# A change to a kernel

A Trainium2 kernel in raw Bass for eight cores. Each change is traced through the code before it is run; then its result is given, and at the end why.

## The inputs

From the reference program:

~~~python
D_MODEL = 1024
BATCH = 1
SEQ = 2048
DEPTH = 1
CHUNK = 64
HEAD_DIM = 64
RMS_EPS = 1e-6
NEG_INF = -1e30
A_HEADS = 8
A_WIDTH = A_HEADS * HEAD_DIM
A_LEFT_CHUNKS = 8
A_BAND = (A_LEFT_CHUNKS + 1) * CHUNK
REL_CLIP = 256
REL_TABLE = 2 * REL_CLIP + 1
B_Q_HEADS = 8
B_KV_HEADS = 2
B_GROUP = B_Q_HEADS // B_KV_HEADS
B_WIDTH = B_Q_HEADS * HEAD_DIM
B_KV_WIDTH = B_KV_HEADS * HEAD_DIM
B_WINDOW = 128
B_WINDOW_CHUNKS = B_WINDOW // CHUNK
B_BAND = B_WINDOW_CHUNKS * CHUNK
N_BRANCHES = 2
IN_WIDTHS = (A_WIDTH, A_WIDTH, A_WIDTH, A_WIDTH,
             B_WIDTH, B_KV_WIDTH, B_KV_WIDTH, B_WIDTH,
             N_BRANCHES * D_MODEL)
IN_COLS = int(sum(IN_WIDTHS))
IN_SPLITS = [int(v) for v in np.cumsum(IN_WIDTHS)[:-1]]
ATTN_SCALE = HEAD_DIM ** -0.5
kernel_name = "hybrid_chunked_relbias_swa_sink_gated"
_drawn_inputs = setup_inputs
def setup_inputs(seed: int = 0) -> dict:
    key = jax.random.key(seed)
    ks = jax.random.split(key, 10)
    f32 = jnp.float32
    x = jax.random.normal(ks[0], (BATCH, SEQ, D_MODEL), f32)
    g_pre = 1.0 + 0.05 * jax.random.normal(ks[1], (DEPTH, D_MODEL), f32)
    w_in = jax.random.normal(ks[2], (DEPTH, D_MODEL, IN_COLS), f32) * D_MODEL ** -0.5
    rel_bias = 0.1 * jax.random.normal(ks[3], (DEPTH, A_HEADS, REL_TABLE), f32)
    sinks = 0.5 * jax.random.normal(ks[4], (DEPTH, B_Q_HEADS), f32)
    w_branch_a = jax.random.normal(ks[5], (DEPTH, A_WIDTH, D_MODEL), f32) * A_WIDTH ** -0.5
    w_branch_b = jax.random.normal(ks[6], (DEPTH, B_WIDTH, D_MODEL), f32) * B_WIDTH ** -0.5
    w_out = jax.random.normal(ks[7], (DEPTH, D_MODEL, D_MODEL), f32) * D_MODEL ** -0.5
    g_post = 1.0 + 0.05 * jax.random.normal(ks[8], (DEPTH, D_MODEL), f32)
    return {"x": x, "g_pre": g_pre, "w_in": w_in, "rel_bias": rel_bias, "sinks": sinks,
            "w_branch_a": w_branch_a, "w_branch_b": w_branch_b, "w_out": w_out,
            "g_post": g_post}
def setup_inputs(seed=0):
    import zlib
    import numpy as np
    out = dict(_drawn_inputs(seed))
    spreads = {}
    factors = {'rel_bias': 2.778, 'sinks': 4.803}
    for name, (base, spread) in spreads.items():
        noise = np.random.default_rng([zlib.crc32(name.encode()), seed]).standard_normal(out[name].shape)
        drawn = base * np.exp(spread * noise) if base else spread * noise
        out[name] = __import__('jax').numpy.asarray(drawn.astype(out[name].dtype))
    for name, factor in factors.items():
        out[name] = (out[name] * factor).astype(out[name].dtype)
    return out
~~~

## The kernel

This version passes the check below. Parts that the changes do not touch are left out, as marked.

~~~python
from contextlib import ExitStack
import concourse.bass as bass
from concourse import mybir
F32 = mybir.dt.float32
F32R = mybir.dt.float32r
BF16 = mybir.dt.bfloat16
ALU = mybir.AluOpType
ACT = mybir.ActivationFunctionType
AX = mybir.AxisListType
NCORES = 8
P = 128
D = 1024
KT = D // P
HD = 64
CHUNK = 64
NH = 8
HP = NH // 2
SEQ = 2048
OWN = SEQ // NCORES
WARM, FILL = 10, 2
HALO = 512
SLAB = HALO + OWN
HALF_SLAB = SLAB // 2
TO, TH, TS = OWN // P, HALO // P, SLAB // P
A_TILES = 5
A_KEYS = A_TILES * P
B_KEYS = 3 * CHUNK
B_SLAB = CHUNK + OWN
REL = 513
REL_ROW = A_KEYS + P
REL_NEAR = REL_ROW - (A_KEYS - 1 - REL // 2)
EPS = 1e-6
STORES = (slice(0, 384), slice(384, 768), slice(768, D))
MASKED = -1e30
FAR = 1e33
MOVED = (1, 3)
STEPS = TO * HP
HALF = D // 2
G_GROUPS = 4
UNIT = 1024
U_VA, U_KB, U_VB, U_KA, U_G, U_M, U_O, UNITS = 0, 4, 5, 6, 26, 42, 50, 58
U_Q = (10, 13, 16, 19)
U_Z = ((12, 15, 18, 21), (22, 23, 24, 25))
SLOTS, RAW_SLOTS = 3, 6
O_ORDER = [(0, 0), (0, 1), (1, 0), (1, 1), (0, 2), (0, 3), (1, 2), (1, 3)]
BANK_COLS = 6
BANK_KB, BANK_VB = 6, 7
BANK_KA = (0, 2, 4, 6)
BANK_Q = (0, 1, 2, 3)
BANK_Z = (6, 4)
BANK_WARM = 7
BANK_G = 6
BANK_PT = (4, 5)
Y0 = 2 * P
def build_program(nc):
    def dram(name, shape, kind="ExternalInput"):
        return nc.dram_tensor(name, shape, F32, kind=kind).ap()
# ... lines 58 to 66 left out
    with ExitStack() as ctx:
        def sb(name, shape, dt=F32):
            at = -(-nc.sbuf_base // 32) * 32
            return ctx.enter_context(nc.sbuf_tensor(name, shape, dt)), at
        def over(name, shape, at, dt=F32):
            return nc.alloc_sbuf_tensor_at(name, shape, dt, offset=at)
        def sem(name):
            return ctx.enter_context(nc.semaphore(name))
        act_hi, _ = sb("act_hi", [P, KT, SLAB], F32R)
        act_lo, _ = sb("act_lo", [P, KT, SLAB], F32R)
        q_hi, q_lo = [a[:, :, 0:HALO].rearrange("p (i j) (b n) -> p i j b n", j=2, b=2) for a in (act_hi, act_lo)]
        mT_hi, mT_lo = act_hi[:, :, 0:OWN], act_lo[:, :, 0:OWN]
        xt, xt_at = sb("xt_raw", [P, KT, SLAB])
        gates = over("gates", [P, TO, G_GROUPS, HALF], xt_at)
        z = over("z", [P, TO, 2, HALF], xt_at + TO * G_GROUPS * HALF * 4)
        k_a, k_a_at = sb("k_a", [P, NH, SLAB], F32R)
        x_sq = over("x_sq", [P, TS, D], k_a_at)
        k_b, _ = sb("k_b", [P, 2, B_SLAB], F32R)
        v_a, v_a_at = sb("v_a", [P, TS, NH * HD])
        m = over("m", [P, TO, D], v_a_at)
        v_b, _ = sb("v_b", [P, TO, 2 * HD])
        v_bh, _ = sb("v_bh", [P, TO, 2 * HD])
        bias, bias_at = sb("bias", [P, NH, A_KEYS])
        kept, _ = sb("kept", [P, NH, len(MOVED), P])
# ... lines 91 to 93 left out
        dist, _ = sb("dist", [P, TO, B_KEYS], BF16)
        pa, pa_at = sb("pa", [P, 2, 2, A_KEYS])
# ... lines 96 to 98 left out
        rstd_cols = over("rstd_cols", [P, SLAB], pb_at)
        side = over("side", [P, TO, HALF], pa_at)
        squares_o = over("squares_o", [P, HALF], pa_at + TO * HALF * 4)
        y, _ = sb("y", [P, 2, P])
        yT_hi, yT_at = sb("yT_hi", [P, KT, OWN], F32R)
        yT_lo, _ = sb("yT_lo", [P, KT, OWN], F32R)
        rel_raw = over("rel_raw", [NH, REL], yT_at)
        rel_row = over("rel_row", [NH, REL_ROW], yT_at + 4 * 520)
        w_raw, _ = sb("w_raw", [P, RAW_SLOTS, UNIT])
        w_hi, _ = sb("w_hi", [P, SLOTS, UNIT], F32R)
        w_lo, _ = sb("w_lo", [P, SLOTS, UNIT], F32R)
        ident, _ = sb("ident", [P, P])
        ones, _ = sb("ones", [P, P])
        small, _ = sb("small_sb", [P, KT + NH + TH + 1])
# ... lines 113 to 116 left out
        nsink, _ = sb("nsink", [P, 2, HP])
        rmax, _ = sb("rmax", [P, 6])
        nmax, _ = sb("nmax", [P, 4])
        rsum, _ = sb("rsum", [P, 2, 4])
        rinv, _ = sb("rinv", [P, 4])
        esink, _ = sb("esink", [P, 2])
        mhalf, _ = sb("mhalf", [P, TS])
        ssx, _ = sb("ssx", [P, TS])
        var, _ = sb("var", [P, TS])
        r0, _ = sb("r0", [P, TS])
        r1, _ = sb("r1", [P, TS])
        rstd, _ = sb("rstd", [P, TS])
        hrstd, _ = sb("hrstd", [P, TO])
        ssq, _ = sb("ssq", [P, 2, TO])
        rstd_o, _ = sb("rstd_o", [P, TO])
        ps = ctx.enter_context(nc.psum_tensor("ps", [P, 8, 512], F32))
        scores = [ps[:, 2 * j:2 * j + 2, :].rearrange("p b n -> p (b n)") for j in range(2)]
        SC_A, SC_B = P, P + A_KEYS
        def as_f32(ap):
            return ap.bitcast(F32)
        def b_thirds(par):
            return pb[:, par, :, :].rearrange("p j n -> p (j n)").rearrange("p (a n) -> p a n", n=P)
        def bank_cols(bank, n):
            return ps[:, bank:bank + 2, :].rearrange("p b n -> p (b n)")[:, 0:n]
        raw_full = [sem(f"raw_full{i}") for i in range(RAW_SLOTS)]
        first_full, first_hi, first_lo = sem("first_full"), sem("first_hi"), sem("first_lo")
        hi_ready, lo_ready, unit_done = sem("hi_ready"), sem("lo_ready"), sem("unit_done")
# ... lines 144 to 156 left out
            sem("va_act"), sem("va_dve"), sem("vb_staged"), sem("vb_turned"), sem("vb_read")
        k_scaled, k_hi, k_done = sem("k_scaled"), sem("k_hi"), sem("k_done")
        q_scaled, q_split, q_done = sem("q_scaled"), sem("q_split"), sem("q_done")
        z_tanh, z_done, gate_read = sem("z_tanh"), sem("z_done"), sem("gate_read")
        qk_done, biased_b, scores_read = sem("qk_done"), sem("biased_b"), sem("scores_read")
        part_max, joint_max = sem("part_max"), sem("joint_max")
        nmax_a, max_b, nmax_b, sink_arg = sem("nmax_a"), sem("max_b"), sem("nmax_b"), sem("sink_arg")
        exp_a, exp_b, exp_sink = sem("exp_a"), sem("exp_b"), sem("exp_sink")
        sum_b, inv_raw, inv_ready = sem("sum_b"), sem("inv_raw"), sem("inv_ready")
        turn = [sem(f"turn{i}") for i in range(4)]
        pt_ready = [sem(f"pt_ready{i}") for i in range(4)]
        pv_done, y_ready, yt_done, yt_hi, yt_read = \
            sem("pv_done"), sem("y_ready"), sem("yt_done"), sem("yt_hi"), sem("yt_read")
        merge_a, merge_b, m_ready, mt_done, mt_hi, mt_lo = \
            [sem(n) for n in ("merge_a", "merge_b", "m_ready", "mt_done", "mt_hi", "mt_lo")]
        row_done, out_sq, weighed, sq_sum, var_o, pow_o, newton_o, added = \
            [sem(n) for n in ("row_done", "out_sq", "weighed", "sq_sum", "var_o", "pow_o", "newton_o", "added")]
        tail_full, stored = sem("tail_full"), sem("stored")
        BIAS_OPS = len(MOVED) + TH + 2
# ... lines 176 to 178 left out
            def load_w(u):
                if u >= RAW_SLOTS:
                    sp.wait_ge(lo_ready, u - RAW_SLOTS + 1)
                sp.dma_start(w_raw[:, u % RAW_SLOTS, :], w_in[u]).then_inc(raw_full[u % RAW_SLOTS], 16)
            def load_x(k):
                sp.dma_start(xt[:, k, :], xt_in[k]).then_inc(x_full[k], 16)
            def halves(region):
                flat = region.rearrange("p n -> (p n)").rearrange("(i p n) -> i p n", i=2, p=P)
                return flat[0], flat[1]
# ... lines 188 to 256 left out
        def _(act):
            def split_hi(u):
                act.wait_ge(raw_full[u % RAW_SLOTS], 16 * (u // RAW_SLOTS + 1))
                if u >= SLOTS:
                    act.wait_ge(unit_done, u - SLOTS + 1)
                act.activation(w_hi[:, u % SLOTS, :], w_raw[:, u % RAW_SLOTS, :], ACT.Copy).then_inc(hi_ready, 1)
            def x_high(k, cols=slice(0, SLAB)):
                act.activation(act_hi[:, k, cols], xt[:, k, cols], ACT.Copy, scale=gpre[:, k:k + 1]).then_inc(x_hi, 1)
            def x_square(tile):
                act.wait_ge(rows_full[tile], 16)
                act.activation(x_sq[:, tile, :], x_sq[:, tile, :], ACT.Square,
                               accum_out=ssx[:, tile:tile + 1]).then_inc(x_squared, 1)
            def k_high(n, dst, src):
                act.wait_ge(k_scaled, n + 1)
                for j in range(2):
                    act.activation(dst(j)[0:HD], src[HD * j:HD * j + HD], ACT.Copy).then_inc(k_hi, 1)
            def v_b_rows():
                act.wait_ge(vb_turned, 1)
                act.wait_ge(consts, 3)
                turned = ps[:, BANK_VB, 0:3 * P].rearrange("p (a n) -> p a n", n=P)
                act.activation(v_b[:, :, :], turned[:, 1:3, :], ACT.Copy).then_inc(vb_read, 1)
                for t in range(TO):
                    for j in range(2):
                        act.activation(v_bh[HD * j:HD * j + HD, t, HD * j:HD * j + HD],
                                       turned[HD * t:HD * t + HD, t, HD * j:HD * j + HD], ACT.Copy).then_inc(vb_read, 1)
            def q_high(hp):
                act.wait_ge(q_scaled, hp + 1)
                src = ps[:, BANK_Q[hp], :].rearrange("p (b n) -> p b n", b=2)
                for j in range(2):
                    for half in range(2):
                        act.activation(q_hi[HD * half:HD * half + HD, hp, j, :, :], src[HD * j:HD * j + HD],
                                       ACT.Copy).then_inc(q_split, 1)
            def z_half(br):
                act.wait_ge(unit_done, U_Z[br][-1] + 1)
                for t in range(TO):
                    act.activation(z[:, t, br, :], ps[:, BANK_Z[br] + t, :], ACT.Tanh, scale=hrstd[:, t:t + 1]).then_inc(z_tanh, 1)
            def gate_half(g):
                act.wait_ge(unit_done, U_G + 4 * g + 4)
                for t in range(TO):
                    act.activation(gates[:, t, g, :], ps[:, BANK_G + t, :], ACT.Tanh, scale=hrstd[:, t:t + 1]).then_inc(gate_read, 1)
            def exps(s):
                par = s % 2
                act.wait_ge(nmax_a, s + 1)
                for j in range(2):
                    act.activation(pa[:, par, j, :], pa[:, par, j, :], ACT.Exp, bias=nmax[:, j:j + 1],
                                   accum_out=rsum[:, par, j:j + 1]).then_inc(exp_a, 1)
                act.wait_ge(nmax_b, s + 1)
                for j in range(2):
                    act.activation(pb[:, par, j, :], pb[:, par, j, :], ACT.Exp, bias=nmax[:, 2 + j:3 + j],
                                   accum_out=rsum[:, par, 2 + j:3 + j]).then_inc(exp_b, 1)
                act.wait_ge(sink_arg, s + 1)
                act.activation(esink[:, :], esink[:, :], ACT.Exp).then_inc(exp_sink, 1)
            def p_turned(s):
                for j in range(2):
                    act.wait_ge(turn[j], s + 1)
                    act.activation(pa[:, s % 2, j, 0:4 * P], ps[:, BANK_PT[j], :], ACT.Copy).then_inc(pt_ready[j], 1)
            def y_high(s):
                hp, t = divmod(s, TO)
                act.wait_ge(yt_done, s + 1)
                act.activation(yT_hi[:, hp::HP, t * P:t * P + P],
                               ps[:, BANK_PT[0], 0:Y0].rearrange("p (b n) -> p b n", b=2), ACT.Copy).then_inc(yt_hi, 1)
            def m_high(c):
                for i in range(2):
                    act.wait_ge(mt_done, 2 * c + i + 1)
                    act.activation(mT_hi[:, 4 * c + 2 * i:4 * c + 2 * i + 2, :],
                                   ps[:, 4 * c + i, :].rearrange("p (k n) -> p k n", k=2), ACT.Copy).then_inc(mt_hi, 1)
            def square(n):
                t, h = divmod(n, 2)
                act.wait_ge(row_done, n + 1)
                if n:
                    act.wait_ge(out_sq, n)
                else:
                    act.wait_ge(m_ready, 2 * TO)
                act.activation(squares_o[:, :], ps[:, 2 * h + t, :], ACT.Square,
                               accum_out=ssq[:, h, t:t + 1]).then_inc(out_sq, 1)
# ... lines 332 to 374 left out
            for u in range(U_Q[0], U_G - 1):
                split_hi(u + 3)
                for hp in range(HP):
                    if u == U_Q[hp] + 1:
                        q_high(hp)
                if u == U_Z[0][-1]:
                    z_half(0)
            exps(0)
            z_half(1)
            for i in range(STEPS):
                if i < STEPS - 1:
                    split_hi(U_G + 2 * i + 2)
# ... lines 387 to 410 left out
        def _(dve):
            def split_lo(u):
                dve.wait_ge(hi_ready, u)
                dve.tensor_tensor(w_lo[:, u % SLOTS, :], w_raw[:, u % RAW_SLOTS, :], as_f32(w_hi[:, u % SLOTS, :]),
                                  ALU.subtract).then_inc(lo_ready, 1)
# ... lines 416 to 425 left out
            def x_low(k):
                dve.wait_ge(x_hi, k + 2)
                dve.scalar_tensor_tensor(out=act_lo[:, k, :], in0=xt[:, k, :], scalar=gpre[:, k:k + 1],
                                         in1=as_f32(act_hi[:, k, :]), op0=ALU.mult, op1=ALU.subtract).then_inc(x_lo, 1)
            def refine(done, n, guess, v, dst):
                t = r1[:, 0:guess.shape[1]]
                dve.scalar_tensor_tensor(out=t, in0=guess, scalar=-0.5, in1=guess, op0=ALU.mult, op1=ALU.mult).then_inc(done, 1)
                dve.wait_ge(done, n + 1)
                dve.tensor_tensor(t, t, v, ALU.mult).then_inc(done, 1)
                dve.wait_ge(done, n + 2)
                dve.scalar_tensor_tensor(out=dst, in0=t, scalar=1.5, in1=guess, op0=ALU.add, op1=ALU.mult).then_inc(done, 1)
                dve.wait_ge(done, n + 3)
            def k_scale(n, cols, c0):
                dve.tensor_tensor(cols, cols, rstd_cols[:, c0:SLAB], ALU.mult).then_inc(k_scaled, 1)
            def k_low(n, dst, src):
                dve.wait_ge(k_hi, 2 * n + 2)
                for j in range(2):
                    o = dve.tensor_tensor(dst(j)[HD:P], src[HD * j:HD * j + HD], as_f32(dst(j)[0:HD]), ALU.subtract)
                o.then_inc(k_done, 1)
            def q_scale(hp):
                cols = ps[:, BANK_Q[hp], :].rearrange("p (b n) -> p b n", b=2)
                dve.wait_ge(unit_done, U_Q[hp] + 2)
                dve.scalar_tensor_tensor(out=cols, in0=cols, scalar=HD ** -0.5,
                                         in1=rstd_cols[:, HALO:SLAB].unsqueeze(1).broadcast_to([P, 2, OWN]),
                                         op0=ALU.mult, op1=ALU.mult).then_inc(q_scaled, 1)
            def q_low(hp):
                src = ps[:, BANK_Q[hp], :].rearrange("p (b n) -> p b n", b=2)
                dve.wait_ge(q_split, 4 * hp + 4)
                for j in range(2):
                    for half in range(2):
                        at = slice(HD * half, HD * half + HD)
                        o = dve.tensor_tensor(q_lo[at, hp, j, :, :], src[HD * j:HD * j + HD],
                                              as_f32(q_hi[at, hp, j, :, :]), ALU.subtract)
                o.then_inc(q_done, 1)
            def z_gate(br):
                for t in range(TO):
                    dve.wait_ge(z_tanh, 2 * br + t + 1)
                    dve.scalar_tensor_tensor(out=z[:, t, br, :], in0=z[:, t, br, :], scalar=1.0,
                                             in1=ps[:, BANK_Z[br] + t, :], op0=ALU.add, op1=ALU.mult).then_inc(z_done, 1)
            def a_tiles(cols):
                return cols.rearrange("p (a n) -> p a n", n=P)
            def softmax_args(s):
                hp, t = divmod(s, TO)
                par = s % 2
                dve.wait_ge(qk_done, s + 1)
                for j in range(2):
                    slope = 2.0 ** (-8.0 / NH * (hp + HP * j + 1))
                    for at, lo, hi in ([(0, 0, B_KEYS)] if j else [(0, CHUNK, B_KEYS), (P, 0, CHUNK)]):
                        o = dve.scalar_tensor_tensor(out=pb[:, par, j, at:at + hi - lo], in0=dist[:, t, lo:hi],
                                                     scalar=-slope, in1=scores[j][:, SC_B + lo:SC_B + hi],
                                                     op0=ALU.mult, op1=ALU.add)
                    o.then_inc(biased_b, 1)
                if t:
                    for j in range(2):
                        dve.tensor_tensor_reduce(a_tiles(pa[:, par, j, :])[:, 0::2, :], a_tiles(scores[j][:, SC_A:SC_A + A_KEYS])[:, 0::2, :],
                                                 a_tiles(bias[:, 2 * hp + j, :])[:, 0::2, :], 1.0, -3e38,
                                                 ALU.add, ALU.max, rmax[:, j:j + 1]).then_inc(part_max, 1)
                        dve.tensor_tensor_reduce(a_tiles(pa[:, par, j, :])[:, 1::2, :], a_tiles(scores[j][:, SC_A:SC_A + A_KEYS])[:, 1::2, :],
                                                 kept[:, 2 * hp + j, :, :], 1.0, -3e38,
                                                 ALU.add, ALU.max, rmax[:, 4 + j:5 + j]).then_inc(scores_read, 1)
                    dve.wait_ge(part_max, 2 * hp + 2)
                    dve.wait_ge(scores_read, 2 * s + 2)
                    dve.tensor_tensor(rmax[:, 0:2], rmax[:, 0:2], rmax[:, 4:6], ALU.max).then_inc(joint_max, 1)
                    dve.wait_ge(joint_max, hp + 1)
                else:
                    for j in range(2):
                        dve.tensor_tensor_reduce(pa[:, par, j, :], scores[j][:, SC_A:SC_A + A_KEYS],
                                                 bias[:, 2 * hp + j, :], 1.0, -3e38,
                                                 ALU.add, ALU.max, rmax[:, j:j + 1]).then_inc(scores_read, 1)
                    dve.wait_ge(scores_read, 2 * s + 2)
                dve.tensor_scalar(nmax[:, 0:2], rmax[:, 0:2], -1.0, None, ALU.mult).then_inc(nmax_a, 1)
                dve.wait_ge(biased_b, 2 * s + 2)
                dve.tensor_reduce(rmax[:, 2:4], pb[:, par, :, :], AX.X, ALU.max).then_inc(max_b, 1)
                dve.wait_ge(max_b, s + 1)
                dve.scalar_tensor_tensor(out=nmax[:, 2:4], in0=rmax[:, 2:4], scalar=-1.0, in1=nsink[:, :, hp],
                                         op0=ALU.mult, op1=ALU.min).then_inc(nmax_b, 1)
                dve.wait_ge(nmax_b, s + 1)
                dve.tensor_tensor(esink[:, :], sink[:, :, hp], nmax[:, 2:4], ALU.add).then_inc(sink_arg, 1)
            def inverse(s):
                t = par = s % TO
                dve.wait_ge(exp_sink, s + 1)
                dve.tensor_tensor(rsum[:, par, 2:4], rsum[:, par, 2:4], esink[:, :], ALU.add).then_inc(sum_b, 1)
                dve.wait_ge(sum_b, s + 1)
                dve.reciprocal(rinv[:, :], rsum[:, par, :]).then_inc(inv_raw, 1)
                dve.wait_ge(inv_raw, s + 1)
                dve.tensor_scalar(rinv[:, :], rinv[:, :], rstd[:, TH + t:TH + t + 1], None, ALU.mult).then_inc(inv_ready, 1)
            def p_turned(s):
                par = s % 2
                dve.wait_ge(turn[2], s + 1)
                dve.tensor_copy(pa[:, par, :, 4 * P:5 * P],
                                ps[:, BANK_PT[0], 0:2 * P].rearrange("p (j n) -> p j n", j=2)).then_inc(pt_ready[2], 1)
                dve.wait_ge(turn[3], s + 1)
                dve.tensor_copy(b_thirds(par), ps[:, BANK_PT[1], 0:3 * P].rearrange("p (a n) -> p a n", n=P))\
                   .then_inc(pt_ready[3], 1)
            def y_gated(s):
                hp, t = divmod(s, TO)
                dve.wait_ge(inv_ready, s + 1)
                dve.wait_ge(pv_done, s + 1)
                for br in range(2):
                    for j in range(2):
                        at = br * P + j * HD
                        o = dve.scalar_tensor_tensor(out=y[:, br, j * HD:j * HD + HD], in0=ps[:, BANK_PT[0], Y0 + at:Y0 + at + HD],
                                                     scalar=rinv[:, 2 * br + j:2 * br + j + 1],
                                                     in1=z[:, t, br, hp * P + j * HD:hp * P + j * HD + HD],
                                                     op0=ALU.mult, op1=ALU.mult)
                o.then_inc(y_ready, 1)
            def y_low(s):
                hp, t = divmod(s, TO)
                dve.wait_ge(yt_hi, s + 1)
                dve.tensor_tensor(yT_lo[:, hp::HP, t * P:t * P + P],
                                  ps[:, BANK_PT[0], 0:Y0].rearrange("p (b n) -> p b n", b=2),
                                  as_f32(yT_hi[:, hp::HP, t * P:t * P + P]), ALU.subtract).then_inc(yt_read, 1)
            def gate_a(c):
                dve.wait_ge(gate_read, 2 * G_GROUPS if c else 3 * TO)
                dve.wait_ge(unit_done, U_M + 4 * c + 3)
                for t in range(TO):
                    dve.scalar_tensor_tensor(out=m[:, t, c * HALF:c * HALF + HALF], in0=gates[:, t, 2 * c, :], scalar=1.0,
                                             in1=ps[:, 4 * c + t, :], op0=ALU.add, op1=ALU.mult).then_inc(merge_a, 1)
            def gate_b(c):
                dve.wait_ge(unit_done, U_M + 4 * c + 4)
                for t in range(TO):
                    dve.scalar_tensor_tensor(out=side[:, t, :], in0=gates[:, t, 2 * c + 1, :], scalar=1.0,
                                             in1=ps[:, 4 * c + 2 + t, :], op0=ALU.add, op1=ALU.mult).then_inc(merge_b, 1)
                for t in range(TO):
                    dve.wait_ge(merge_b, 2 * c + t + 1)
                    dve.tensor_tensor(m[:, t, c * HALF:c * HALF + HALF], m[:, t, c * HALF:c * HALF + HALF],
                                      side[:, t, :], ALU.add).then_inc(m_ready, 1)
            def m_low(c):
                for i in range(2):
                    dve.wait_ge(mt_hi, 2 * c + i + 1)
                    at = slice(4 * c + 2 * i, 4 * c + 2 * i + 2)
                    dve.tensor_tensor(mT_lo[:, at, :], ps[:, 4 * c + i, :].rearrange("p (k n) -> p k n", k=2),
                                      as_f32(mT_hi[:, at, :]), ALU.subtract).then_inc(mt_lo, 1)
            def weigh(h, t):
                dve.wait_ge(out_sq, 2 * t + h + 1)
                dve.scalar_tensor_tensor(out=out_rows[:, t, h * HALF:h * HALF + HALF], in0=ps[:, 2 * h + t, :], scalar=-0.5,
                                         in1=gpost[:, h * HALF:h * HALF + HALF], op0=ALU.mult, op1=ALU.mult).then_inc(weighed, 1)
# ... lines 563 to 609 left out
            for u in range(U_Q[0], U_G - 1):
# ... lines 611 to 614 left out
                for hp in range(HP):
                    if u == U_Q[hp] + 1:
                        q_low(hp)
                if u == U_Z[0][-1]:
                    z_gate(0)
                if u == U_Z[1][1]:
                    dve.wait_ge(bias_ready, BIAS_OPS)
                    dve.wait_ge(dist_ready, 2)
                    dve.wait_ge(nsink_ready, 1)
                    softmax_args(0)
            inverse(0)
            z_gate(1)
            softmax_args(1)
            p_turned(0)
            split_lo(U_G + 2)
# ... lines 630 to 684 left out
        def _(pe):
            def three(out_ap, lhs, rhs, start, stop):
                (lh, ll), (rh, rl) = lhs, rhs
                pe.matmul(out_ap, lh, rh, start=start, stop=False)
                pe.matmul(out_ap, lh, rl, start=False, stop=False)
                return pe.matmul(out_ap, ll, rh, start=False, stop=stop)
            def w_tile(u, k):
                return w_hi[:, u % SLOTS, k * P:k * P + P], w_lo[:, u % SLOTS, k * P:k * P + P]
            def w_row(u, i):
                return (w_hi[:, u % SLOTS, i * HALF:i * HALF + HALF], w_lo[:, u % SLOTS, i * HALF:i * HALF + HALF])
            def x_cols(k, c0, c1=SLAB):
                return act_hi[:, k, c0:c1], act_lo[:, k, c0:c1]
            def x_tile(k, tile):
                return x_cols(k, tile * P, tile * P + P)
            def yT_tile(k, t):
                return yT_hi[:, k, t * P:t * P + P], yT_lo[:, k, t * P:t * P + P]
            def mT_tile(k, t):
                return mT_hi[:, k, t * P:t * P + P], mT_lo[:, k, t * P:t * P + P]
            def row_part(u, quarter, bank, part):
                i, t = divmod(part, TO)
                k = 2 * quarter + i
                mm = three(ps[:, bank + t, :], x_tile(k, TH + t), w_row(u, i), k == 0, k == KT - 1)
                if part == 2 * TO - 1:
                    mm.then_inc(unit_done, 1)
            def gate_part(u, parts):
                g, first = (u - U_G) // 4, (u - U_G) % 4 == 0
                pe.wait_ge(lo_ready, u + 1)
                for part in parts:
                    if first and part < TO and g:
                        pe.wait_ge(gate_read, TO * (g - 1) + part + 1)
                    row_part(u, (u - U_G) % 4, BANK_G, part)
            def scores_of(s):
                hp, t = divmod(s, TO)
                if s:
                    pe.wait_ge(scores_read, 2 * s)
                for j in range(2):
                    for br, head, c0, m0, n in ((0, k_a[:, 2 * hp + j, :], t * P, SC_A, 3 * P),
                                                (0, k_a[:, 2 * hp + j, :], (t + 3) * P, SC_A + 3 * P, 2 * P),
                                                (1, k_b[:, j, :], t * P, SC_B, B_KEYS)):
                        cols = slice(t * P, t * P + P)
                        pe.matmul(scores[j][:, m0:m0 + n], q_hi[:, hp, j, br, cols], head[:, c0:c0 + n],
                                  start=True, stop=False)
                        mm = pe.matmul(scores[j][:, m0:m0 + n], q_lo[:, hp, j, br, cols], head[:, c0:c0 + n],
                                       start=False, stop=True)
                mm.then_inc(qk_done, 1)
            def turn_a(s):
                for j in range(2):
                    pe.wait_ge(exp_a, 2 * s + j + 1)
                    for x in range(4):
                        mm = pe.transpose(ps[:, BANK_PT[j], x * P:x * P + P], pa[:, s % 2, j, x * P:x * P + P], ident[:, :])
                    mm.then_inc(turn[j], 1)
            def turn_rest(s):
                pe.wait_ge(pt_ready[0], s + 1)
                for j in range(2):
                    mm = pe.transpose(ps[:, BANK_PT[0], j * P:j * P + P], pa[:, s % 2, j, 4 * P:5 * P], ident[:, :])
                mm.then_inc(turn[2], 1)
                pe.wait_ge(pt_ready[1], s + 1)
                pe.wait_ge(exp_b, 2 * s + 2)
                for x in range(3):
                    mm = pe.transpose(ps[:, BANK_PT[1], x * P:x * P + P], b_thirds(s % 2)[:, x, :], ident[:, :])
                mm.then_inc(turn[3], 1)
            def values_of(s):
                hp, t = divmod(s, TO)
                pe.wait_ge(pt_ready[2], s + 1)
                for j in range(2):
                    for x in range(A_TILES):
                        pe.matmul(ps[:, BANK_PT[0], Y0 + j * HD:Y0 + j * HD + HD], pa[:, s % 2, j, x * P:x * P + P],
                                  v_a[:, t + x, (2 * hp + j) * HD:(2 * hp + j + 1) * HD],
                                  start=(x == 0), stop=(x == A_TILES - 1))
                pe.wait_ge(pt_ready[3], s + 1)
                pt = b_thirds(s % 2)
                yb = Y0 + 2 * HD
                pe.matmul(ps[:, BANK_PT[0], yb:yb + 2 * HD], pt[:, 1, :], v_bh[:, t, :], start=True, stop=False)
                for j in range(2):
                    mm = pe.matmul(ps[:, BANK_PT[0], yb + j * HD:yb + j * HD + HD], pt[:, 2 * j, :],
                                   v_b[:, t, j * HD:j * HD + HD], start=False, stop=j == 1)
                mm.then_inc(pv_done, 1)
            def turn_y(s):
                pe.wait_ge(y_ready, s + 1)
                for br in range(2):
                    mm = pe.transpose(ps[:, BANK_PT[0], br * P:br * P + P], y[:, br, :], ident[:, :])
                mm.then_inc(yt_done, 1)
            def turn_m(c):
                pe.wait_ge(m_ready, 2 * c + 2)
                for kk in range(4):
                    for t in range(TO):
                        c0 = (kk % 2) * OWN + t * P
                        mm = pe.transpose(ps[:, 4 * c + kk // 2, c0:c0 + P],
                                          m[:, t, (4 * c + kk) * P:(4 * c + kk + 1) * P], ident[:, :])
                    if kk % 2:
                        mm.then_inc(mt_done, 1)
# ... lines 776 to 784 left out
            def out_part(u, t):
                h, pair = O_ORDER[u - U_O]
                for i in range(2):
                    k = 2 * pair + i
                    mm = three(ps[:, 2 * h + t, :], mT_tile(k, t), w_row(u, i), k == 0, k == KT - 1)
                return mm
            def keep_busy(n):
                for i in range(n):
                    pe.matmul(ps[:, BANK_WARM, 0:P], ones[:, :], ones[:, :], start=True, stop=True)
# ... lines 794 to 832 left out
            for n in range(HP):
# ... lines 834 to 845 left out
                if n == 0:
# ... lines 847 to 850 left out
                    mm.then_inc(vb_turned, 1)
            def q_unit(hp, br):
                u = U_Q[hp] + br
                pe.wait_ge(lo_ready, u + 1)
                for k in range(KT):
                    mm = three(ps[:, BANK_Q[hp], br * OWN:br * OWN + OWN], w_tile(u, k), x_cols(k, HALO), k == 0, k == KT - 1)
                mm.then_inc(unit_done, 1)
            def z_unit(br, quarter):
                u = U_Z[br][quarter]
                pe.wait_ge(lo_ready, u + 1)
                for part in range(2 * TO):
                    row_part(u, quarter, BANK_Z[br], part)
            pe.wait_ge(k_done, 2)
            q_unit(0, 0)
            q_unit(0, 1)
            pe.wait_ge(k_done, HP + 1)
            z_unit(0, 0)
            q_unit(1, 0)
            q_unit(1, 1)
            z_unit(0, 1)
            q_unit(2, 0)
            q_unit(2, 1)
            z_unit(0, 2)
            q_unit(3, 0)
            q_unit(3, 1)
            z_unit(0, 3)
            z_unit(1, 0)
            z_unit(1, 1)
            pe.wait_ge(q_done, HP)
            scores_of(0)
            z_unit(1, 2)
            z_unit(1, 3)
            pe.wait_ge(ident_ready, 1)
            pe.wait_ge(z_done, TO)
            for i in range(STEPS):
                ua, ub = U_G + 2 * i, U_G + 2 * i + 1
                last = i == STEPS - 1
                if not last:
                    scores_of(i + 1)
                if last:
                    gate_part(ua, range(2))
                if i:
                    turn_y(i - 1)
                gate_part(ua, range(2, 4) if last else range(4))
                if i:
                    pe.wait_ge(yt_read, i)
                else:
                    pe.wait_ge(z_done, 2 * TO)
                turn_a(i)
                gate_part(ub, range(2))
                turn_rest(i)
                gate_part(ub, range(2, 4))
                values_of(i)
            pe.wait_ge(scores_read, 2 * STEPS)
            for u in range(U_M, U_O):
                if u == U_M:
                    pe.wait_ge(yt_read, STEPS - 2)
                elif u == U_M + 1:
                    turn_y(STEPS - 1)
                elif u == U_M + 2:
                    pe.wait_ge(yt_read, STEPS)
                elif u == U_M + 6:
                    pe.wait_ge(gate_read, TO * G_GROUPS)
                elif u == U_M + 7:
                    turn_m(0)
# ... lines 916 to 932 left out
def lay_out(x, g_pre, w_in, rel_bias, sinks, w_branch_a, w_branch_b, w_out, g_post):
    import numpy as np
    w = w_in[0]
    c_qa, c_ka, c_va, c_za, c_qb, c_kb, c_vb, c_zb, c_g = 0, 512, 1024, 1536, 2048, 2560, 2688, 2816, 3328
    def columns(a):
        return a.reshape(KT, P, P).transpose(1, 0, 2).reshape(P, UNIT)
    def rows(a, pair):
        return a[2 * pair * P:2 * pair * P + 2 * P].reshape(2, P, HALF).transpose(1, 0, 2).reshape(P, UNIT)
    pairs = np.concatenate([np.arange(HD) + (HP * j + i) * HD for i in range(HP) for j in range(2)])
    zb, wb = w[:, c_zb:c_zb + NH * HD][:, pairs], w_branch_b[0][pairs]
    qb = w[:, c_qb:c_qb + NH * HD][:, pairs]
    def halves(block):
        return np.concatenate(np.split(block, 2, axis=1)).reshape(block.shape)
# ... lines 946 to 949 left out
    middle = {}
    for n in range(HP):
        middle[U_Q[n]] = columns(w[:, c_qa + n * P:c_qa + n * P + P])
        middle[U_Q[n] + 1] = columns(qb[:, n * P:n * P + P])
    for br, a in enumerate((w[:, c_za:c_za + HALF], zb)):
        middle.update({U_Z[br][i]: rows(a, i) for i in range(4)})
    units += [middle[u] for u in sorted(middle)]
    for c in (0, D, HALF, D + HALF):
        units += [rows(w[:, c_g + c:c_g + c + HALF], i) for i in range(4)]
# ... lines 959 to 965 left out
    for core in range(NCORES):
# ... lines 967 to 977 left out
def kernel(**inputs):
    import numpy as np
    import concourse.bacc as bacc
    from concourse.bass_utils import run_bass_kernel_spmd
    maps = lay_out(**{name: np.asarray(a) for name, a in inputs.items()})
    nc = bacc.Bacc("TRN2", target_bir_lowering=False, num_devices=1, dynamic_dma_scratch_size=1024)
    build_program(nc)
    r = run_bass_kernel_spmd(nc, maps, core_ids=list(range(NCORES)))
    return np.concatenate([r.results[c]["out"].reshape(OWN, D) for c in range(NCORES)]).reshape(1, SEQ, D)
~~~

## The check

Each version is built for the chip and then run in the instruction-level simulator with its race detector on. The run must end, and the outputs must be finite and agree with the reference within bounds. A version can fail by a data race, a semaphore race, a deadlock, NaN or inf, wrong values, a read of memory that it has not written, or a refusal by the build. The simulator fills memory that was never written with NaN and refuses most reads of bytes that still belong to an earlier tile. The race detector takes semaphore waits and drains, with what follows from them, as order. Queue order serves between TensorE's matmuls and transposes, except in the row-tile case below; on another engine it does not order a compute instruction's write after an earlier compute instruction's read, whatever the distance. It also counts as data races, when nothing orders them, two engines on one PSUM bank and 32-partition quadrant, reads included; two matmuls from different row tiles of one tiling mode into one bank and quadrant; and two Pool instructions in which different Q7 cores both read or both write the same 16 partitions, the cores being counted from each operand's start partition. A wait on an engine's compute instruction covers its earlier compute instructions. Most reads of SBUF or PSUM bytes last written under another tensor's name are refused, padding included.

## Change 1, to the kernel above

~~~diff
--- before.py
+++ after.py
@@ -40,14 +40,14 @@
 UNIT = 1024
 U_VA, U_KB, U_VB, U_KA, U_G, U_M, U_O, UNITS = 0, 4, 5, 6, 26, 42, 50, 58
 U_Q = (10, 13, 16, 19)
-U_Z = ((12, 15, 18, 21), (22, 23, 24, 25))
+U_Z = (12, 15, 18, 21, 22, 23, 24, 25)
 SLOTS, RAW_SLOTS = 3, 6
 O_ORDER = [(0, 0), (0, 1), (1, 0), (1, 1), (0, 2), (0, 3), (1, 2), (1, 3)]
 BANK_COLS = 6
 BANK_KB, BANK_VB = 6, 7
 BANK_KA = (0, 2, 4, 6)
 BANK_Q = (0, 1, 2, 3)
-BANK_Z = (6, 4)
+BANK_Z = (6, 7, 4, 5)
 BANK_WARM = 7
 BANK_G = 6
 BANK_PT = (4, 5)
@@ -78,7 +78,7 @@
         mT_hi, mT_lo = act_hi[:, :, 0:OWN], act_lo[:, :, 0:OWN]
         xt, xt_at = sb("xt_raw", [P, KT, SLAB])
         gates = over("gates", [P, TO, G_GROUPS, HALF], xt_at)
-        z = over("z", [P, TO, 2, HALF], xt_at + TO * G_GROUPS * HALF * 4)
+        zT = over("zT", [P, HP, 2, OWN], xt_at + TO * G_GROUPS * HALF * 4)
         k_a, k_a_at = sb("k_a", [P, NH, SLAB], F32R)
         x_sq = over("x_sq", [P, TS, D], k_a_at)
         k_b, _ = sb("k_b", [P, 2, B_SLAB], F32R)
@@ -100,6 +100,7 @@
         side = over("side", [P, TO, HALF], pa_at)
         squares_o = over("squares_o", [P, HALF], pa_at + TO * HALF * 4)
         y, _ = sb("y", [P, 2, P])
+        share, _ = sb("share", [P, 2, P])
         yT_hi, yT_at = sb("yT_hi", [P, KT, OWN], F32R)
         yT_lo, _ = sb("yT_lo", [P, KT, OWN], F32R)
         rel_raw = over("rel_raw", [NH, REL], yT_at)
@@ -118,7 +119,7 @@
         rmax, _ = sb("rmax", [P, 6])
         nmax, _ = sb("nmax", [P, 4])
         rsum, _ = sb("rsum", [P, 2, 4])
-        rinv, _ = sb("rinv", [P, 4])
+        rinv, _ = sb("rinv", [P, 4, HD])
         esink, _ = sb("esink", [P, 2])
         mhalf, _ = sb("mhalf", [P, TS])
         ssx, _ = sb("ssx", [P, TS])
@@ -157,16 +158,15 @@
             sem("va_act"), sem("va_dve"), sem("vb_staged"), sem("vb_turned"), sem("vb_read")
         k_scaled, k_hi, k_done = sem("k_scaled"), sem("k_hi"), sem("k_done")
         q_scaled, q_split, q_done = sem("q_scaled"), sem("q_split"), sem("q_done")
-        z_tanh, z_done, gate_read = sem("z_tanh"), sem("z_done"), sem("gate_read")
+        z_scaled, z_tanh, z_done, gate_read = sem("z_scaled"), sem("z_tanh"), sem("z_done"), sem("gate_read")
         qk_done, biased_b, scores_read = sem("qk_done"), sem("biased_b"), sem("scores_read")
         part_max, joint_max = sem("part_max"), sem("joint_max")
         nmax_a, max_b, nmax_b, sink_arg = sem("nmax_a"), sem("max_b"), sem("nmax_b"), sem("sink_arg")
         exp_a, exp_b, exp_sink = sem("exp_a"), sem("exp_b"), sem("exp_sink")
-        sum_b, inv_raw, inv_ready = sem("sum_b"), sem("inv_raw"), sem("inv_ready")
+        sum_b, inv_ready, inv_turned, share_ready = sem("sum_b"), sem("inv_ready"), sem("inv_turned"), sem("share_ready")
         turn = [sem(f"turn{i}") for i in range(4)]
         pt_ready = [sem(f"pt_ready{i}") for i in range(4)]
-        pv_done, y_ready, yt_done, yt_hi, yt_read = \
-            sem("pv_done"), sem("y_ready"), sem("yt_done"), sem("yt_hi"), sem("yt_read")
+        pv_done, y_ready, yt_hi, yt_read = sem("pv_done"), sem("y_ready"), sem("yt_hi"), sem("yt_read")
         merge_a, merge_b, m_ready, mt_done, mt_hi, mt_lo = \
             [sem(n) for n in ("merge_a", "merge_b", "m_ready", "mt_done", "mt_hi", "mt_lo")]
         row_done, out_sq, weighed, sq_sum, var_o, pow_o, newton_o, added = \
@@ -286,10 +286,10 @@
                     for half in range(2):
                         act.activation(q_hi[HD * half:HD * half + HD, hp, j, :, :], src[HD * j:HD * j + HD],
                                        ACT.Copy).then_inc(q_split, 1)
-            def z_half(br):
-                act.wait_ge(unit_done, U_Z[br][-1] + 1)
-                for t in range(TO):
-                    act.activation(z[:, t, br, :], ps[:, BANK_Z[br] + t, :], ACT.Tanh, scale=hrstd[:, t:t + 1]).then_inc(z_tanh, 1)
+            def z_curve(hp):
+                act.wait_ge(z_scaled, hp + 1)
+                act.activation(ps[:, BANK_Z[hp], :].rearrange("p (b n) -> p b n", b=2), zT[:, hp, :, :], ACT.Tanh,
+                               scale=0.5).then_inc(z_tanh, 1)
             def gate_half(g):
                 act.wait_ge(unit_done, U_G + 4 * g + 4)
                 for t in range(TO):
@@ -312,9 +312,8 @@
                     act.activation(pa[:, s % 2, j, 0:4 * P], ps[:, BANK_PT[j], :], ACT.Copy).then_inc(pt_ready[j], 1)
             def y_high(s):
                 hp, t = divmod(s, TO)
-                act.wait_ge(yt_done, s + 1)
-                act.activation(yT_hi[:, hp::HP, t * P:t * P + P],
-                               ps[:, BANK_PT[0], 0:Y0].rearrange("p (b n) -> p b n", b=2), ACT.Copy).then_inc(yt_hi, 1)
+                act.wait_ge(y_ready, s + 1)
+                act.activation(yT_hi[:, hp::HP, t * P:t * P + P], y[:, :, :], ACT.Copy).then_inc(yt_hi, 1)
             def m_high(c):
                 for i in range(2):
                     act.wait_ge(mt_done, 2 * c + i + 1)
@@ -377,10 +376,11 @@
                 for hp in range(HP):
                     if u == U_Q[hp] + 1:
                         q_high(hp)
-                if u == U_Z[0][-1]:
-                    z_half(0)
+                for hp in range(HP - 1):
+                    if u == U_Z[2 * hp + 1]:
+                        z_curve(hp)
             exps(0)
-            z_half(1)
+            z_curve(HP - 1)
             for i in range(STEPS):
                 if i < STEPS - 1:
                     split_hi(U_G + 2 * i + 2)
@@ -457,11 +457,14 @@
                         o = dve.tensor_tensor(q_lo[at, hp, j, :, :], src[HD * j:HD * j + HD],
                                               as_f32(q_hi[at, hp, j, :, :]), ALU.subtract)
                 o.then_inc(q_done, 1)
-            def z_gate(br):
-                for t in range(TO):
-                    dve.wait_ge(z_tanh, 2 * br + t + 1)
-                    dve.scalar_tensor_tensor(out=z[:, t, br, :], in0=z[:, t, br, :], scalar=1.0,
-                                             in1=ps[:, BANK_Z[br] + t, :], op0=ALU.add, op1=ALU.mult).then_inc(z_done, 1)
+            def z_scale(hp):
+                dve.wait_ge(unit_done, U_Z[2 * hp + 1] + 1)
+                dve.tensor_tensor(zT[:, hp, :, :], ps[:, BANK_Z[hp], :].rearrange("p (b n) -> p b n", b=2),
+                                  rstd_cols[:, HALO:SLAB].unsqueeze(1).broadcast_to([P, 2, OWN]), ALU.mult).then_inc(z_scaled, 1)
+            def z_gate(hp):
+                dve.wait_ge(z_tanh, hp + 1)
+                dve.scalar_tensor_tensor(out=zT[:, hp, :, :], in0=ps[:, BANK_Z[hp], :].rearrange("p (b n) -> p b n", b=2),
+                                         scalar=1.0, in1=zT[:, hp, :, :], op0=ALU.add, op1=ALU.mult).then_inc(z_done, 1)
             def a_tiles(cols):
                 return cols.rearrange("p (a n) -> p a n", n=P)
             def softmax_args(s):
@@ -502,13 +505,11 @@
                 dve.wait_ge(nmax_b, s + 1)
                 dve.tensor_tensor(esink[:, :], sink[:, :, hp], nmax[:, 2:4], ALU.add).then_inc(sink_arg, 1)
             def inverse(s):
-                t = par = s % TO
+                par = s % TO
                 dve.wait_ge(exp_sink, s + 1)
                 dve.tensor_tensor(rsum[:, par, 2:4], rsum[:, par, 2:4], esink[:, :], ALU.add).then_inc(sum_b, 1)
                 dve.wait_ge(sum_b, s + 1)
-                dve.reciprocal(rinv[:, :], rsum[:, par, :]).then_inc(inv_raw, 1)
-                dve.wait_ge(inv_raw, s + 1)
-                dve.tensor_scalar(rinv[:, :], rinv[:, :], rstd[:, TH + t:TH + t + 1], None, ALU.mult).then_inc(inv_ready, 1)
+                dve.reciprocal(rinv[:, :, :], rsum[:, par, :].unsqueeze(2).broadcast_to([P, 4, HD])).then_inc(inv_ready, 1)
             def p_turned(s):
                 par = s % 2
                 dve.wait_ge(turn[2], s + 1)
@@ -519,21 +520,18 @@
                    .then_inc(pt_ready[3], 1)
             def y_gated(s):
                 hp, t = divmod(s, TO)
-                dve.wait_ge(inv_ready, s + 1)
+                dve.wait_ge(inv_turned, s + 1)
+                dve.wait_ge(z_done, hp + 1)
+                dve.tensor_tensor(share[:, :, :], ps[:, BANK_PT[0], 0:Y0].rearrange("p (b n) -> p b n", b=2),
+                                  zT[:, hp, :, t * P:t * P + P], ALU.mult).then_inc(share_ready, 1)
+                dve.wait_ge(share_ready, s + 1)
                 dve.wait_ge(pv_done, s + 1)
-                for br in range(2):
-                    for j in range(2):
-                        at = br * P + j * HD
-                        o = dve.scalar_tensor_tensor(out=y[:, br, j * HD:j * HD + HD], in0=ps[:, BANK_PT[0], Y0 + at:Y0 + at + HD],
-                                                     scalar=rinv[:, 2 * br + j:2 * br + j + 1],
-                                                     in1=z[:, t, br, hp * P + j * HD:hp * P + j * HD + HD],
-                                                     op0=ALU.mult, op1=ALU.mult)
-                o.then_inc(y_ready, 1)
+                dve.tensor_tensor(y[:, :, :], ps[:, BANK_PT[0], Y0:2 * Y0].rearrange("p (b n) -> p b n", b=2),
+                                  share[:, :, :], ALU.mult).then_inc(y_ready, 1)
             def y_low(s):
                 hp, t = divmod(s, TO)
                 dve.wait_ge(yt_hi, s + 1)
-                dve.tensor_tensor(yT_lo[:, hp::HP, t * P:t * P + P],
-                                  ps[:, BANK_PT[0], 0:Y0].rearrange("p (b n) -> p b n", b=2),
+                dve.tensor_tensor(yT_lo[:, hp::HP, t * P:t * P + P], y[:, :, :],
                                   as_f32(yT_hi[:, hp::HP, t * P:t * P + P]), ALU.subtract).then_inc(yt_read, 1)
             def gate_a(c):
                 dve.wait_ge(gate_read, 2 * G_GROUPS if c else 3 * TO)
@@ -615,15 +613,19 @@
                 for hp in range(HP):
                     if u == U_Q[hp] + 1:
                         q_low(hp)
-                if u == U_Z[0][-1]:
-                    z_gate(0)
-                if u == U_Z[1][1]:
+                for hp in range(HP - 1):
+                    if u == U_Z[2 * hp + 1]:
+                        z_scale(hp)
+                    if u == U_Z[2 * hp + 1] + 1:
+                        z_gate(hp)
+                if u == U_Z[5]:
                     dve.wait_ge(bias_ready, BIAS_OPS)
                     dve.wait_ge(dist_ready, 2)
                     dve.wait_ge(nsink_ready, 1)
                     softmax_args(0)
             inverse(0)
-            z_gate(1)
+            z_scale(HP - 1)
+            z_gate(HP - 1)
             softmax_args(1)
             p_turned(0)
             split_lo(U_G + 2)
@@ -743,27 +745,28 @@
                 for x in range(3):
                     mm = pe.transpose(ps[:, BANK_PT[1], x * P:x * P + P], b_thirds(s % 2)[:, x, :], ident[:, :])
                 mm.then_inc(turn[3], 1)
+            def turn_inverse(s):
+                pe.wait_ge(inv_ready, s + 1)
+                pe.wait_ge(pt_ready[2], s + 1)
+                for br in range(2):
+                    mm = pe.transpose(ps[:, BANK_PT[0], br * P:br * P + P],
+                                      rinv[:, 2 * br:2 * br + 2, :].rearrange("p j n -> p (j n)"), ident[:, :])
+                mm.then_inc(inv_turned, 1)
             def values_of(s):
                 hp, t = divmod(s, TO)
-                pe.wait_ge(pt_ready[2], s + 1)
-                for j in range(2):
-                    for x in range(A_TILES):
-                        pe.matmul(ps[:, BANK_PT[0], Y0 + j * HD:Y0 + j * HD + HD], pa[:, s % 2, j, x * P:x * P + P],
-                                  v_a[:, t + x, (2 * hp + j) * HD:(2 * hp + j + 1) * HD],
+                ya, yb = Y0, Y0 + P
+                for x in range(A_TILES):
+                    for j in range(2):
+                        pe.matmul(ps[j * HD:j * HD + HD, BANK_PT[0], ya:ya + P],
+                                  v_a[:, t + x, (2 * hp + j) * HD:(2 * hp + j + 1) * HD], pa[:, s % 2, j, x * P:x * P + P],
                                   start=(x == 0), stop=(x == A_TILES - 1))
                 pe.wait_ge(pt_ready[3], s + 1)
                 pt = b_thirds(s % 2)
-                yb = Y0 + 2 * HD
-                pe.matmul(ps[:, BANK_PT[0], yb:yb + 2 * HD], pt[:, 1, :], v_bh[:, t, :], start=True, stop=False)
-                for j in range(2):
-                    mm = pe.matmul(ps[:, BANK_PT[0], yb + j * HD:yb + j * HD + HD], pt[:, 2 * j, :],
-                                   v_b[:, t, j * HD:j * HD + HD], start=False, stop=j == 1)
+                pe.matmul(ps[:, BANK_PT[0], yb:yb + P], v_bh[:, t, :], pt[:, 1, :], start=True, stop=False)
+                for j in range(2):
+                    mm = pe.matmul(ps[j * HD:j * HD + HD, BANK_PT[0], yb:yb + P], v_b[:, t, j * HD:j * HD + HD],
+                                   pt[:, 2 * j, :], start=False, stop=True)
                 mm.then_inc(pv_done, 1)
-            def turn_y(s):
-                pe.wait_ge(y_ready, s + 1)
-                for br in range(2):
-                    mm = pe.transpose(ps[:, BANK_PT[0], br * P:br * P + P], y[:, br, :], ident[:, :])
-                mm.then_inc(yt_done, 1)
             def turn_m(c):
                 pe.wait_ge(m_ready, 2 * c + 2)
                 for kk in range(4):
@@ -855,58 +858,53 @@
                 for k in range(KT):
                     mm = three(ps[:, BANK_Q[hp], br * OWN:br * OWN + OWN], w_tile(u, k), x_cols(k, HALO), k == 0, k == KT - 1)
                 mm.then_inc(unit_done, 1)
-            def z_unit(br, quarter):
-                u = U_Z[br][quarter]
+            def z_unit(n):
+                u, (hp, br) = U_Z[n], divmod(n, 2)
                 pe.wait_ge(lo_ready, u + 1)
-                for part in range(2 * TO):
-                    row_part(u, quarter, BANK_Z[br], part)
+                for k in range(KT):
+                    mm = three(ps[:, BANK_Z[hp], br * OWN:br * OWN + OWN], w_tile(u, k), x_cols(k, HALO), k == 0, k == KT - 1)
+                mm.then_inc(unit_done, 1)
             pe.wait_ge(k_done, 2)
             q_unit(0, 0)
             q_unit(0, 1)
             pe.wait_ge(k_done, HP + 1)
-            z_unit(0, 0)
+            z_unit(0)
             q_unit(1, 0)
             q_unit(1, 1)
-            z_unit(0, 1)
+            z_unit(1)
             q_unit(2, 0)
             q_unit(2, 1)
-            z_unit(0, 2)
+            z_unit(2)
             q_unit(3, 0)
             q_unit(3, 1)
-            z_unit(0, 3)
-            z_unit(1, 0)
-            z_unit(1, 1)
+            z_unit(3)
+            z_unit(4)
+            z_unit(5)
             pe.wait_ge(q_done, HP)
             scores_of(0)
-            z_unit(1, 2)
-            z_unit(1, 3)
+            z_unit(6)
+            z_unit(7)
             pe.wait_ge(ident_ready, 1)
-            pe.wait_ge(z_done, TO)
+            pe.wait_ge(z_done, 2)
             for i in range(STEPS):
                 ua, ub = U_G + 2 * i, U_G + 2 * i + 1
-                last = i == STEPS - 1
-                if not last:
+                if i < STEPS - 1:
                     scores_of(i + 1)
-                if last:
-                    gate_part(ua, range(2))
+                gate_part(ua, range(4))
                 if i:
-                    turn_y(i - 1)
-                gate_part(ua, range(2, 4) if last else range(4))
-                if i:
-                    pe.wait_ge(yt_read, i)
+                    pe.wait_ge(y_ready, i)
                 else:
-                    pe.wait_ge(z_done, 2 * TO)
+                    pe.wait_ge(z_done, HP)
                 turn_a(i)
                 gate_part(ub, range(2))
                 turn_rest(i)
                 gate_part(ub, range(2, 4))
+                turn_inverse(i)
                 values_of(i)
             pe.wait_ge(scores_read, 2 * STEPS)
             for u in range(U_M, U_O):
                 if u == U_M:
-                    pe.wait_ge(yt_read, STEPS - 2)
-                elif u == U_M + 1:
-                    turn_y(STEPS - 1)
+                    pe.wait_ge(yt_read, STEPS // 2)
                 elif u == U_M + 2:
                     pe.wait_ge(yt_read, STEPS)
                 elif u == U_M + 6:
@@ -951,8 +949,9 @@
     for n in range(HP):
         middle[U_Q[n]] = columns(w[:, c_qa + n * P:c_qa + n * P + P])
         middle[U_Q[n] + 1] = columns(qb[:, n * P:n * P + P])
-    for br, a in enumerate((w[:, c_za:c_za + HALF], zb)):
-        middle.update({U_Z[br][i]: rows(a, i) for i in range(4)})
+    for n, u in enumerate(U_Z):
+        hp, br = divmod(n, 2)
+        middle[u] = columns((w[:, c_za:c_za + HALF], zb)[br][:, hp * P:hp * P + P])
     units += [middle[u] for u in sorted(middle)]
     for c in (0, D, HALF, D + HALF):
         units += [rows(w[:, c_g + c:c_g + c + HALF], i) for i in range(4)]
~~~

### Trace

1. Hunks, in order.
 - `U_Z` becomes flat (12,15,18,21,22..25); `BANK_Z` becomes (6,7,4,5), one bank per head pair.
 - `z` becomes `zT` [P,4,2,256] at the same offset. `share` is new, and `rinv` grows to [P,4,64].
 - Semaphores: `z_scaled`, `inv_turned`, `share_ready` are added; `inv_raw`, `yt_done` go.
 - ACT: `z_half` becomes `z_curve` (tanh from zT into PSUM). `y_high` reads `y` after `y_ready`.
 - DVE: `z_scale` and `z_gate` work per pair; `inverse` has one broadcast reciprocal; `y_gated` makes `share`, then `y`; `y_low` reads `y`.
 - PE: `turn_inverse` is added. `values_of` swaps operands and writes [d, query]. `turn_y` goes, `z_unit` uses column units, and the step loop waits on `y_ready`.
 - Host: z weights use `columns`.

2. Space. In bytes per partition, act_hi, act_lo, xt and k_a take 98304; k_b 2560; v_a 12288; v_b and v_bh 2048; bias 20480; kept 8192; dist 768; pa 10240; pb 3072 if it is [P,2,2,192]; y 1024; yT 16384; w_raw 24576; w_hi and w_lo 24576; ident and ones 1024; small 96. That makes 225632. Fifteen small tensors at 32 each give 226112. The change adds 1024 + 992, giving 228128. Against 229376 - 1024 of scratch, about 228,200, fewer than 100 bytes remain. Some declarations are left out, so the exact total cannot be formed; the printed part fits narrowly.

3. zT overlay. gates takes 2*4*512*4 = 16384 bytes, zT 4*2*256*4 = 8192, sum 24576 = 8*768*4, exactly xt. `z_scale(0)` now writes at u=15. It waits `unit_done` 16, and those matmuls use act_hi and act_lo of all eight k, made from xt. That is behind the split of xt. No fault in the printed lines.

4. Is `rstd_cols` still alive for `z_scale(3)`, which runs after `softmax_args(0)`? It overlays pb. pb[:,0] is elements 0..383 and pb[:,1] is 384..767; `rstd_cols[:, HALO:SLAB]` is 512..767. Step 0 writes only par 0, and `softmax_args(1)` comes after `z_gate(3)`, which waits `z_tanh` 4, itself behind `z_scaled` 4. The bytes are intact, and the overwrite is ordered.

5. Z banks.
 - Pair 0: units 12 and 15 fill the halves of bank 6, after `k_done` 5. `z_scale(0)` waits 16, ACT waits `z_scaled` 1 and writes bank 6, `z_gate(0)` waits `z_tanh` 1.
 - Pair 1 works in bank 7 with units 18 and 21.
 - Pairs 2 and 3 use banks 4 and 5 with units 22..25.
 - Gate parts in banks 6,7 follow `z_done` 2; `turn_a(0)` in banks 4,5 follows `z_done` 4.
 The second half's start clears bits of the finished first half, whose data remains. Each DVE op takes one PSUM tensor input. Writes are fp32. This part holds.

6. Does the z order deadlock? At u=15 ACT issues `split_hi(18)` before `z_curve(0)`; DVE needs only PE unit 15 for `z_scale(0)`. At the end ACT runs `exps(0)`, then `z_curve(3)`; DVE runs `inverse(0)` (exp_sink 1), then `z_scale(3)` (unit_done 26). PE reaches unit 25 without waiting for either. No cycle in view.

7. Values. Before: (tanh(z*hrstd)+1)*z*rstd/sum. Now zT = z*rstd, tanh(0.5*zT), (1+tanh)*zT, times 1/sum. These agree with hrstd as half of rstd. `columns` gives weight tiles [k, 128] with output [z column, row], as q has. `turn_inverse` turns [query,(j,64)] into [(j,d),query], matching `zT[:, hp, br, t*P..]`.

8. `values_of` products: lhsT v [keys,64], moving pa [keys,128], output partitions 64j..64j+63. The two j groups interleave in bank 4, but a start clears only its own quadrants, so j=1 does not disturb j=0; the Trainium skill's PSUM page states groups in different quadrants are independent. For branch b the 128-row start comes first, and both j pieces add onto set bits. Column tiles at 0 and 64 with K=128 share one row tile. Sound.

9. Removed waits on DVE.
 - `inv_raw` separated two rinv writes; only one remains.
 - rinv is rewritten by `inverse(s+1)`. It could not precede `y_gated(s)` in the passing order, because the old `y_gated(s)` read rinv. `y_gated(s)` now waits `inv_turned` s+1, so PE's read is covered.
 - y is rewritten in `y_gated(s+1)` after `share_ready` s+2, which covers the earlier `y_low(s)`. `yt_hi` in `y_low` covers ACT.
 - share is rewritten after `y_low(s)` waited `yt_hi`, hence after `y_ready` s+1.
 Each of these has an edge.

10. Bank 4 within a step. PE issues `turn_rest(s)`, two gate parts, `turn_inverse(s)`, then `values_of(s)`. `turn_inverse` waits `inv_ready` and `pt_ready[2]` s+1, and writes bank 4 columns 0:256 on all partitions, with `inv_turned` on the last. DVE wakes at `dve.wait_ge(inv_turned, s + 1)` and reads `ps[:, BANK_PT[0], 0:Y0]`: bank 4, all quadrants. Meanwhile PE enters `values_of(s)` and writes `ps[j * HD:j * HD + HD, BANK_PT[0], ya:ya + P]`: bank 4, columns 256:384, ten matmuls, both halves of the partitions. Does any PE wait hold them behind the share read?
 The removed first line of `values_of` was `pt_ready[2]`, now in `turn_inverse`. The next wait is `pt_ready[3]` s+1, reached only after the ten matmuls.

11. Could `pt_ready[3]` cover the share read at least for the later three? `p_turned(s)` increments both `pt_ready[2]` and `pt_ready[3]`. `turn_inverse(s)` waits for the former, so on DVE `p_turned(s)` precedes `y_gated(s)`, and its increment says nothing about share. `share_ready` is waited only by DVE itself. `y_ready` is waited by PE in the next step. So at s=0: `inv_turned`=1, DVE reads bank 4 while PE writes bank 4 with no edge in either direction. DVE's wait `pv_done` 1 stands after the share instruction, too late to order it. Disjoint columns do not help: the PSUM page counts any two engines on one bank and quadrant. It repeats for s=0..7.

12. Remaining places. `turn_a(i)` waits `y_ready` i, after both DVE reads. ACT's bank 4 read is behind `pt_ready[0]`, waited in `turn_rest`. At `U_M`, `yt_read` 4 covers pairs 0 and 1. Unit U_M+1 formerly ran at yt_read 6, so it cannot need pair 3; merge_unit is left out, and whether it uses pair 2 is not shown. It does not affect the earlier step 0 event.

13. Weighing. The arithmetic, overlay and z banks appear consistent. The space margin is thin but not shown exceeded. The unordered bank 4 access between the share multiply and the first value matmuls exists on every step, beginning with s=0, and no printed or possible DVE placement removes it. The forecast is a data race reported on PSUM bank 4.

Verdict before the run: it fails with a data race (chance of passing: 4 in 100).

### Result

The version failed with a data race.

~~~text
PsumBankConflict: PSUM bank conflict (core 0): DVE READ(ps) and the earlier PE WRITE(ps) both use PSUM bank 4, partitions 0-31, and nothing orders them: the earlier instruction is PE instruction #859 and engine DVE is only synchronized with PE instructions through #848.
Prior Instruction I-2162 :  PE Matmult wait:S[pt_ready3]>=1 out=[dt.float32@ps_set+2432:[[4096, 128], [1, 128]]] in=[dt.float32@pb_set+128:[[768, 128], [1, 128]], dt.float32@v_bh_set:[[256, 128], [1, 128]]] start_tensor_calc=True stop_tensor_calc=False tile_size=(128, 128) tile_position=(0, 0) 
Current Instruction I-891 : DVE TensorTensor wait:S[z_done]>=1 out=[dt.float32@share_set:[[256, 128], [1, 256]]] in=[dt.float32@ps_set+2048:[[4096, 128], [1, 256]], dt.float32@zT_50_set:[[2048, 128], [256, 2], [1, 128]]] op=AluOpType.mult  update:S[share_ready]++1
~~~

## Trying a fix

Steps 10 and 11 found it. I-891 is the `share` multiply; #848 is the last `turn_inverse` transpose. #859, I-2162, is the `v_bh` matmul, after the ten matmuls, #849 to #858. PE needs a `share_ready` wait before the first of them.

~~~diff
--- before.py
+++ after.py
@@ -756,4 +756,5 @@
                 hp, t = divmod(s, TO)
                 ya, yb = Y0, Y0 + P
+                pe.wait_ge(share_ready, s + 1)
                 for x in range(A_TILES):
                     for j in range(2):
~~~

Every value write to bank 4 now follows the share read, and `y_ready` orders the next step. A cycle is the risk: DVE must reach `y_gated(s)` before work that needs scores of s+2. Single `rinv` and `esink` force `y_gated(s)`, `inverse(s+1)`, `softmax_args(s+2)` in that order, so none is expected. No bytes are added; a hidden later fault in left-out lines remains possible. Chance of passing: 84 in 100.

The patched version passed the check.

The pass confirms that the added `share_ready` wait orders the value matmuls behind the share read, and that no deadlock follows; the patched version was not run on a chip. It cures the fault: neither the ten A matmuls nor the `v_bh` matmul that the message names can now overlap the `share` multiply. The forecast's order of DVE calls rests partly on the left-out loop. Moving `dve.wait_ge(pv_done, s + 1)` ahead of the `share` multiply is another place to mend, untested.

## Why change 1 failed

The rule is in the message and the PSUM page: two engines on one bank and quadrant need an order, even at disjoint columns.

In the kernel before the change, `y_gated` waited `pv_done` before all four of its bank 4 reads, and `turn_y` waited `y_ready`.

By the PSUM page a real overlap raises `PSUM_COLLISION` and mostly gives the reader wrong data, so a run on a chip can return wrong results (not run).

The trace in hindsight. Step 12 has one figure wrong: before the change the PE loop already waited `yt_read` 7 ahead of `turn_a(7)`, so unit U_M+1 ran behind 7, not 6. Its conclusion about pair 3 still holds, since step 7 was not yet covered. Steps 10 and 11 decided the case, and they hold. Step 10 stressed the ten matmuls at columns 256:384; the message names the eleventh, at 384:512, which is unordered for the same reason.

The patched version's pass settles, for the checker, step 2's thin space margin, since the repair adds no bytes. Step 12's doubt over pair 2 is settled without the repair: PE waits `y_ready` 7 ahead of `turn_a(7)`, and with the DVE order given below `y_low(5)` comes before `y_gated(6)`, so unit U_M+1 already ran behind steps 0 to 5. Step 9's order of `y_low(s)` before `y_gated(s+1)` lies in the left-out DVE loop, but the earlier kernel forces it: there `y_gated(s+1)` waited a `pv_done` that came after PE's wait for `yt_read` s+1. The change shows no edit to that loop.

To carry over. When a change adds an early read of a PSUM bank by another engine between two groups of TensorE writes, check that the later writes wait on something raised after that read, or that the read waits on something raised after those writes, or place the early result in another bank or in quadrants that the writes do not touch.
